# A change to a kernel

A Trainium2 kernel in raw Bass. Each change is traced through the code before it is run; then its result is given, and at the end why.

## The inputs

From the reference program:

~~~python
D_MODEL = 1024
BATCH = 1
SEQ = 256
DEPTH = 2
MLA_HEADS = 6
MLA_Q_RANK = 384
MLA_KV_RANK = 256
MLA_NOPE = 64
MLA_ROPE = 32
MLA_QK = MLA_NOPE + MLA_ROPE
MLA_V = 64
DIFF_HEADS = 4
DIFF_QK = 64
DIFF_V = 2 * DIFF_QK
GQA_HEADS = 6
GQA_KV_HEADS = 2
GQA_GROUP = GQA_HEADS // GQA_KV_HEADS
GQA_DIM = 64
GRID_W = 64
Q_BLOCK = 128
ROPE_THETA = 10000.0
EPS = 1e-6
FFN_HIDDEN = -(-(8 * D_MODEL) // (3 * 256)) * 256
IN_SIZES = [
    MLA_Q_RANK, MLA_KV_RANK, MLA_ROPE,
    DIFF_HEADS * 2 * DIFF_QK, DIFF_HEADS * 2 * DIFF_QK, DIFF_HEADS * DIFF_V,
    GQA_HEADS * GQA_DIM, GQA_KV_HEADS * GQA_DIM, GQA_KV_HEADS * GQA_DIM,
]
IN_WIDTH = sum(IN_SIZES)
IN_OFFSETS = [int(v) for v in np.cumsum(IN_SIZES)[:-1]]
MIX_WIDTH = MLA_HEADS * MLA_V + DIFF_HEADS * DIFF_V + GQA_HEADS * GQA_DIM
POOL_GROUPS = 4
POOL_WINDOWS = (2, 4, 8, 16)
POOL_WIDTH = 3 * D_MODEL // 8
POOL_GROUP_DIM = POOL_WIDTH // POOL_GROUPS
CONV_WIDTH = 3 * D_MODEL // 8
HEAD_DIM = 64
CONV_K = 3
def setup_inputs(seed=0):
    out = dict(first_inputs(seed))
    for name, value in second_inputs(seed + 1).items():
        if name != "x":
            out[name + "_2"] = value
    return out
def setup_inputs(seed=0):
    import zlib
    import numpy as np
    out = dict(_drawn_inputs(seed))
    spreads = {}
    factors = {'mla_q_norm': 8.0,
     'mla_kv_norm': 8.0,
     'mla_q_gain': 8.0,
     'mla_k_gain': 8.0,
     'diff_q_gain': 2.79,
     'diff_out_gain': 2.895,
     'gqa_q_gain': 8.0,
     'gqa_k_gain': 8.0,
     'norm_mix_pre_2': 3.499,
     'norm_mix_post_2': 5.174,
     'pool_scale_2': 4.071,
     'norm_mem_pre_2': 5.235,
     'norm_mem_post_2': 5.22,
     'norm_memkv_2': 3.581,
     'norm_ffn_pre_2': 3.696,
     'norm_ffn_post_2': 5.362}
    for name, (base, spread) in spreads.items():
        noise = np.random.default_rng([zlib.crc32(name.encode()), seed]).standard_normal(out[name].shape)
        drawn = base * np.exp(spread * noise) if base else spread * noise
        out[name] = __import__('jax').numpy.asarray(drawn.astype(out[name].dtype))
    for name, factor in factors.items():
        out[name] = (out[name] * factor).astype(out[name].dtype)
    return out
~~~

## The kernel

This version passes the check below. Parts that the changes do not touch are left out, as marked.

~~~python
import math
from contextlib import ExitStack
import numpy as np
import concourse.bass as bass
from concourse import mybir
F32 = mybir.dt.float32
F32R = mybir.dt.float32r
I32 = mybir.dt.int32
ALU = mybir.AluOpType
ACT = mybir.ActivationFunctionType
AX = mybir.AxisListType
P = 128
DM = 1024
T = 256
QT = T // P
DEPTH = 2
KD = DM // P
EPS = 1e-6
PAIR = 2 * T
MLA_H, MLA_QR, MLA_KVR, NOPE, ROPE, MLA_V = 6, 384, 256, 64, 32, 64
MLA_QK = NOPE + ROPE
DIF_H, DIF_D = 4, 64
DIF_V = 2 * DIF_D
GQA_H, GQA_KV, GQA_D = 6, 2, 64
GRID_W = 64
FF = -(-(8 * DM) // (3 * 256)) * 256
KF = FF // P
# ... lines 28 to 33 left out
C_GK = C_GQ + GQA_H * GQA_D
C_GV = C_GK + GQA_KV * GQA_D
POOLS = (2, 4, 8, 16)
NP_ = len(POOLS)
# ... lines 38 to 41 left out
NG = len(DILS)
DH, DHD = 4, 64
AW = NG * DH * DHD
# ... lines 45 to 50 left out
PI = math.pi
# ... lines 52 to 59 left out
def turn(pairs):
# ... lines 61 to 65 left out
def constants():
    cols = {}
    def put(name, a):
        full = np.zeros((P, a.shape[1]), np.float32)
        full[: a.shape[0]] = a
        cols[name] = full
# ... lines 72 to 107 left out
    at, n = {}, 0
    for k, a in cols.items():
        at[k] = (n, n + a.shape[1])
        n += a.shape[1]
    return at, np.ascontiguousarray(np.concatenate(list(cols.values()), 1))
class Stream:
# ... lines 114 to 123 left out
    def cut(self):
# ... lines 125 to 131 left out
        for source, row, cols, (c, o, rows, width) in self.blocks:
# ... lines 133 to 138 left out
    def __init__(self, name, stream, source, operand, cols, rows, feature=True, cut=False, slot=0, part=None):
        self.name, self.operand, self.feature, self.part = name, operand, feature, part
# ... lines 141 to 147 left out
def first_jobs(stream):
    jobs = {}
    def job(name, *a, **k):
        jobs[name] = Job(name, stream, *a, **k)
    def cols(first, tiles, w=P):
        return [[(first + i * w, w)] for i in range(tiles)]
    full = even(KD)
    job("cq0", "w_in", "x", cols(0, 2), full, cut=True)
    job("cq1", "w_in", "x", cols(256, 1), full)
    job("ckv", "w_in", "x", cols(C_KV, 2), full)
    job("dq0", "w_in", "x", cols(C_DQ, 2), full)
    job("kr", "w_in", "x", [[(C_KR - NOPE, MLA_QK)]], full)
    for name, first in (("dk0", C_DK), ("g0", C_GQ), ("g1", C_GQ + T), ("dq1", C_DQ + T), ("dk1", C_DK + T)):
# ... lines 161 to 180 stand in the diff
        job(f"up{i}", "w_gate_up", "x2", cols(FF + i * T, 2), full)
    for i in range(4):
        job(f"down{i}", "w_down", "h", cols(i * T, 2), even(KF))
        if i < 2:
            stream.cut()
    return jobs
def second_jobs(stream):
    jobs = {}
    def job(name, *a, **k):
        jobs[name] = Job(name, stream, *a, **k)
    def cols(first, tiles, w=P):
        return [[(first + i * w, w)] for i in range(tiles)]
# ... lines 193 to 203 stand in the diff
    job("bxb2", "w_in_2", "x", [[(bx + 2 * P, P)], [(bb + 2 * P, P)]], full)
# ... lines 205 to 210 stand in the diff
                job(f"pool{g}", "pool_w_2", "pooled", [], [])
                jobs[f"pool{g}"].tiles = [[(n,) + stream.add("pool_w_2", n * PG, PG, [(0, PG)])] for n in (2 * g, 2 * g + 1)]
        job(f"gate{i}", "w_in_2", "x", cols(gates + i * T, 2), full)
# ... lines 214 to 242 left out
    at, n = {}, 0
    for name, c in gain_columns(block):
        at[name] = n
# ... lines 246 to 248 left out
    at, n = gain_places(block)
# ... lines 250 to 269 left out
class Signals:
    def __init__(self, ctx, nc, known, before=None, layers=1):
        self.ctx, self.nc, self.known, self.before, self.layers = ctx, nc, known or {}, before, layers
        self.sems = before.sems if before else {}
        self.marks, self.credit, self.last, self.writing, self.layer = {}, {}, {}, None, 0
    def sem(self, what):
        if what not in self.sems:
            self.sems[what] = self.ctx.enter_context(self.nc.semaphore(what))
        return self.sems[what]
    def mark(self, what, key=0):
        keys = self.marks.setdefault(what, [])
        assert (key not in keys) == (self.layer == 0), (what, key)
        if self.layer == 0:
            keys.append(key)
        self.last[self.writing] = what, key
        return self.sem(what), 1
# ... lines 286 to 292 left out
    def at(self, layer, what, key=0):
        keys = self.known.get(what, [key])
        return self.sem(what), layer * len(keys) + keys.index(key) + 1 + self.start(what)
    def a_layer_before(self, layer, what, key=0):
        keys = self.known.get(what, [key])
        return self.sem(what), (layer - 1) * len(keys) + keys.index(key) + 1 + self.start(what)
# ... lines 299 to 302 left out
def transformer(nc, known, stream_a, jobs_a, stream_b, jobs_b, const_at,
                x_in, mem_in, pos_in, w_a, w_b, gains_a, gains_b, consts, out):
    ctx = ExitStack()
    with ctx:
        A = Signals(ctx, nc, known and known[0], layers=DEPTH)
        A.credit = {"raw_free": RAW, "split_free": SPLIT, "x_new": 2 * KD // 2}
        B = Signals(ctx, nc, known and known[1], before=A, layers=DEPTH)
# ... lines 310 to 313 left out
        def place(name, cols, dt=F32, at=None):
# ... lines 315 to 373 left out
        a1 = Area(arena)
# ... lines 375 to 384 left out
        CC = a1.place("latent", (5, T))
        MH = a1.place("mix_hi", (10, T), F32R)
        ML = a1.place("mix_lo", (10, T), F32R)
# ... lines 388 to 390 left out
        HH = a2.place("hidden_hi", (KF, T), F32R)
        HL = a2.place("hidden_lo", (KF, T), F32R)
# ... lines 393 to 407 left out
        PAD = 16
        PIN = place("pool_in", (NP_, PAD + T), F32, yat)
# ... lines 410 to 413 left out
        PW = g1.place("pool_window0", (NP_, PAD + T))
        PW2 = g1.place("pool_window1", (NP_, PAD + T))
# ... lines 416 to 436 left out
        bank = [ctx.enter_context(nc.psum_tensor(f"bank{i}", [P, PAIR], F32)) for i in range(BANKS)]
# ... lines 438 to 450 left out
        class Plan:
# ... lines 452 to 467 left out
            def chunk_range(self, first, last):
                return set(range(self.jobs[first].tiles[0][0][1], self.last_chunk(last) + 1))
            def last_chunk(self, name):
                return self.jobs[name].tiles[-1][-1][1]
        def split_hi(pl, act, l, upto):
            s = pl.s
            while pl.hi_next < min(upto + 1, pl.stream.chunks):
# ... lines 475 to 481 left out
                nc.scalar.activation(whi[c % SPLIT][:, 0:n], raw[c % RAW][:, 0:n], ACT.Copy).then_inc(*s.mark("weights_hi", c))
                pl.hi_next += 1
        def split_lo(pl, dve, l, upto):
            s = pl.s
            while pl.lo_next < min(upto + 1, pl.stream.chunks):
                c = pl.lo_next
                n = pl.stream.used[c]
                if c not in pl.of_pool:
                    dve.wait_ge(*s.at(l, "weights_hi", c))
                    nc.vector.tensor_tensor(wlo[c % SPLIT][:, 0:n], raw[c % RAW][:, 0:n],
                                            whi[c % SPLIT][:, 0:n].bitcast(F32), ALU.subtract).then_inc(*s.mark("raw_free", c))
                pl.lo_next += 1
        def pool_lo(pl, pool, l, upto):
            s = pl.s
            while pl.pool_next <= upto:
                c = pl.pool_next
                pl.pool_next += 1
                if c in pl.of_pool:
                    n = pl.stream.used[c]
                    pool.wait_ge(*s.at(l, "weights_hi", c))
                    nc.gpsimd.tensor_tensor(wlo[c % SPLIT][:, 0:n], raw[c % RAW][:, 0:n],
                                            whi[c % SPLIT][:, 0:n].bitcast(F32), ALU.subtract).then_inc(*s.mark("raw_free_pool", c))
# ... lines 504 to 507 left out
        def scalar_next_chunks(pl, act, l):
            after, m = next_layer(pl, l)
# ... lines 510 to 515 left out
        def pool_next_chunks(pl, pool, l):
            after, m = next_layer(pl, l)
# ... lines 518 to 565 left out
        def products(pl, pe, l, name):
# ... lines 567 to 572 left out
            first = True
            for t, tile in enumerate(job.tiles):
                for k, (slot, c, o, rows, width) in enumerate(tile):
# ... lines 576 to 578 left out
                    if (job.operand, slot) not in pl.ready:
                        pe.wait_ge(*s.at(l, *ready(slot)))
# ... lines 581 to 592 left out
                    else:
                        for m in range(QT):
                            dst = score_bank[m][:, :] if name in WIDE else ps[:, m * width:(m + 1) * width]
                            first = k == 0 if name in WIDE else first
# ... lines 597 to 601 left out
                            first = False
                    if o + width == pl.stream.used[c]:
                        pl.unfreed = c
                        if tile is not job.tiles[-1] or not last_k or job.part == "first":
# ... lines 606 to 608 left out
        WIDE = ("v0", "mv")
# ... lines 610 to 682 left out
        def vector_norm_out(pl, dve, l, tag, src, gains, lo, hi):
            s = pl.s
            dve.wait_ge(*s.at(l, "filled", f"{tag}_factor"))
            factor = pl.bank(f"{tag}_factor")[:, 0:T]
# ... lines 687 to 689 left out
            for k in range(KD):
                dve.wait_ge(*s.at(l, "norm_hi", (tag, k)))
                nc.vector.tensor_tensor(lo[:, k, :], Y[:, k, :], hi[:, k, :].bitcast(F32),
                                        ALU.subtract).then_inc(*s.mark("norm_lo", (tag, k)))
        def scalar_norm_out(pl, act, l, tag, hi):
            s = pl.s
            src = MR if tag == "mem" else Y
            for k in range(KD):
                act.wait_ge(*s.at(l, "norm_n", (tag, k)))
                nc.scalar.activation(hi[:, k, :], src[:, k, :], ACT.Copy).then_inc(*s.mark("norm_hi", (tag, k)))
        sum_bank, spread_bank = turn_bank
        def scalar_front(pl, act, l, tag, i, gains, ready):
# ... lines 702 to 706 left out
            for k in (2 * i, 2 * i + 1):
                nc.scalar.activation(XH[:, k, :], X[:, k, :], ACT.Copy, scale=gains(k)).then_inc(*s.mark("norm_hi", (tag, k)))
# ... lines 709 to 711 left out
        def vector_front(pl, dve, l, tag, i, gains):
            s = pl.s
            for k in (2 * i, 2 * i + 1):
                dve.wait_ge(*s.at(l, "norm_hi", (tag, k)))
                nc.vector.scalar_tensor_tensor(out=XL[:, k, :], in0=X[:, k, :], scalar=gains(k), in1=XH[:, k, :].bitcast(F32),
                                               op0=ALU.mult, op1=ALU.subtract).then_inc(*s.mark("norm_lo", (tag, k)))
# ... lines 718 to 727 left out
        def vector_mean(pl, dve, l, tag):
# ... lines 729 to 731 left out
            if pl.number == 0 and tag == "n1":
                mean = sum_bank[:, 0:4].rearrange("p (a n) -> p a n", a=1).to_broadcast([P, 2, 4])
                nc.vector.tensor_scalar(two(NEPS[:, :]), mean, EPS / DM, EPS * EPS, ALU.mult, ALU.add).then_inc(*s.mark("scaled_eps"))
# ... lines 735 to 753 left out
        class Heads:
# ... lines 755 to 764 left out
            def factor(self, n):
# ... lines 766 to 854 left out
        def scalar_turned(pl, act, l, h, n):
# ... lines 856 to 862 left out
            nc.scalar.activation(h.probs_t[:, :, :], two(h.turned[:, :]), ACT.Copy).then_inc(*s.mark("head_probs_t", u))
# ... lines 864 to 888 left out
        qk_jobs = [("dq0", 0, "dif", P), ("dk0", 4, "dif", P), ("g0", 8, "gqa", P), ("g1", 10, "gqa", P),
                   ("dq1", 2, "dif", P), ("dk1", 6, "dif", P)]
        qk_jobs += [(f"uk{i}", 18 + 2 * i, "mla", MLA_QK) for i in range(3)] + [(f"uq{i}", 12 + 2 * i, "mla", MLA_QK) for i in range(3)]
# ... lines 892 to 897 stand in the diff
        order_a += [("latent", 0), ("job", "dk0"), ("turn", "dq0"), ("spread", "latent"), ("job", "g0"), ("turn", "dk0"),
# ... lines 899 to 915 stand in the diff
        n = KF // 2 - 1
        order_a += [("ffn_hi", n - 1), ("ffn_in", n), ("ffn_lo", n - 1), ("ffn_out", n), ("ffn_hi", n), ("ahead", f"up{n}"), ("ffn_lo", n)]
        order_a += [("job", "down0"), ("root_table", "down")] + [("job", f"down{i}") for i in range(1, 4)]
        def free_a(name):
            if name in ("cq0", "cq1", "ckv"):
# ... lines 921 to 939 left out
        for kind, name in order_a:
# ... lines 941 to 948 left out
            elif kind == "spread_keys":
                uses_a.append((f"{name}_factor", ("qk_rope", name)))
            elif kind == "lambda":
                uses_a.append(("lam_sum", ("lam_exp", 0)))
            elif kind == "dif_sum":
                uses_a.append(("dif_sum", ("dif_root", 0)))
            elif kind == "dif_spread":
                uses_a += [("dif_factor0", ("dif_n", 0)), ("dif_factor1", ("dif_n", 1))]
# ... lines 957 to 965 stand in the diff
        def factor_of(name, tile, half):
            i = QK_NAMES.index(name)
            return HFACT[:, i, 4 * tile + half:4 * tile + half + 3:2]
        def dif_pair(h):
            halves = [slice(c * 64, c * 64 + 64) for c in range(2)]
            return {"qk": [(QK[r, h, :], QK[r, 4 + h, :]) for r in halves],
                    "factor": [factor_of(f"dq{h // 2}", h % 2, c) for c in range(2)],
# ... lines 973 to 1026 left out
        def vector_pair_in(dve, l, i):
            s = A
            p = i - 3
            if DIF_H <= p < PAIRS:
                dve.wait_ge(*s.at(l, "mix_hi", p))
                nc.vector.tensor_tensor(ML[:, p, :], out_bank[:, 0:T], MH[:, p, :].bitcast(F32), ALU.subtract).then_inc(*s.mark("mix_lo", p))
            if i < PAIRS:
                if i >= 1:
                    dve.wait_ge(*s.at(l, "pair_exp", 2 * i - 1))
                for c in range(2):
# ... lines 1037 to 1040 left out
                    nc.vector.tensor_tensor(top, top, pairs_a[i]["factor"][c], ALU.mult).then_inc(*s.mark("pair_max", 2 * i + c))
# ... lines 1042 to 1061 left out
        def scalar_pair_out(act, l, i):
# ... lines 1063 to 1074 left out
            if 0 <= p < PAIRS:
# ... lines 1076 to 1078 left out
                for dst, src in zip(PTA, turned_of(p)):
                    ins = nc.scalar.activation(dst[:, :, :], two(src[:, :]), ACT.Copy)
                ins.then_inc(*s.mark("pair_probs_t", p))
            p = i - 2
            if 0 <= p < PAIRS:
                act.wait_ge(*s.at(l, "pair_heads", p))
                if p < DIF_H:
# ... lines 1086 to 1092 stand in the diff
                   "mla_q_gain": (ROW[:, 46:47], MLA_QK ** -0.5)}
        def tensor_a(pe, l):
            A.layer = l
# ... lines 1096 to 1099 left out
            for kind, name in order_a:
# ... lines 1101 to 1119 left out
                    nc.tensor.matmul(ps[:, 0:2], ones[0:DIF_D, :], ROW[0:DIF_D, 40:42], start=True, stop=True).then_inc(*s.mark("filled", "lam_sum"))
# ... lines 1121 to 1124 left out
                elif kind == "latent":
                    ps = start_use(pl, pe, l, "latent_sum")
                    pe.wait_ge(*s.at(l, "latent_sq", "ckv"))
# ... lines 1128 to 1145 left out
                                     QK[0:rows, at:at + 2, :].rearrange("p a n -> p (a n)"),
                                     start=True, stop=True).then_inc(*s.mark("filled", f"{name}_turn"))
                elif kind == "pair_in":
# ... lines 1149 to 1155 stand in the diff
                elif kind == "dif_sum":
                    ps = start_use(pl, pe, l, "dif_sum")
                    pe.wait_ge(*s.at(l, "dif_sq", DIF_H - 1))
                    for o in range(DIF_H * QT):
                        ins = nc.tensor.matmul(ps[:, 2 * o:2 * o + 2], SQ[:, 4 + o // QT, (o % QT) * P:(o % QT + 1) * P], ones[:, 0:2],
                                               start=True, stop=True)
                    ins.then_inc(*s.mark("filled", "dif_sum"))
                elif kind == "dif_spread":
# ... lines 1164 to 1182 left out
        def scalar_hidden(act, l, i):
            s = A
            act.wait_ge(*s.at(l, "hidden", i))
            nc.scalar.activation(HH[:, 2 * i:2 * i + 2, :], hid(i), ACT.Copy).then_inc(*s.mark("hidden_hi", i))
        def vector_gate(dve, l, i):
            s = A
            dve.wait_ge(*s.at(l, "filled", f"gate{i}"))
            if i >= 1:
                dve.wait_ge(*s.at(l, "gated", i - 1))
            nc.vector.tensor_tensor(two(PART[:, :]), two(plan_a.bank(f"gate{i}")[:, :]), twice(RB), ALU.mult).then_inc(*s.mark("gate_in", i))
        def vector_hidden(dve, l, i):
# ... lines 1194 to 1201 left out
            dve.wait_ge(*s.at(l, "filled", f"up{i}"))
# ... lines 1203 to 1205 left out
        def vector_hidden_lo(dve, l, i):
            s = A
            dve.wait_ge(*s.at(l, "hidden_hi", i))
            for t in range(2):
                nc.vector.tensor_tensor(HL[:, 2 * i + t, :], hid(i)[:, t, :], HH[:, 2 * i + t, :].bitcast(F32), ALU.subtract)\
                  .then_inc(*s.mark("hidden_lo", 2 * i + t))
        def scalar_a(act, l):
# ... lines 1213 to 1216 left out
            for kind, name in order_a:
# ... lines 1218 to 1228 left out
                        scalar_front_squares(pl, act, l, name, i)
                elif kind == "mean":
                    scalar_mean(pl, act, l, name)
# ... lines 1232 to 1238 stand in the diff
                if kind == "root_table":
                    load_root_table(name)
                if kind == "job":
# ... lines 1242 to 1245 left out
                    if name in ("cq0", "cq1", "ckv"):
# ... lines 1247 to 1249 left out
                        nc.scalar.activation(CC[:, a:b, :], src, ACT.Copy).then_inc(*s.mark("latent_raw", name))
# ... lines 1251 to 1291 left out
                elif kind == "keys":
                    act.wait_ge(*s.at(l, "qk_rope", "g1"))
                    for kv in range(2):
                        for half in range(2):
                            ins = nc.scalar.activation(KS[half * 64:half * 64 + 64, kv, :], QK[kv * 64:kv * 64 + 64, 11, :], ACT.Copy)
# ... lines 1297 to 1299 left out
                elif kind == "dif_sum":
                    act.wait_ge(*s.at(l, "filled", "dif_sum"))
                    nc.scalar.activation(OROOT[:, :], pl.bank("dif_sum")[:, 0:16], ACT.Sqrt, scale=1.0 / DIF_V, bias=eps_col)\
                      .then_inc(*s.mark("dif_root"))
# ... lines 1304 to 1310 stand in the diff
        def hid(i):
            return two(T1[:, :]) if i % 2 == 0 else two(T2[:, :])
        def vector_a(dve, l):
# ... lines 1314 to 1317 left out
            for kind, name in order_a:
                if kind == "lambda":
                    dve.wait_ge(*s.at(l, "lam_exp"))
                    nc.vector.scalar_tensor_tensor(out=NLAM, in0=ROW[:, 43:44], scalar=gain_a("lambda_init"), in1=ROW[:, 42:43],
                                                   op0=ALU.subtract, op1=ALU.subtract).then_inc(*s.mark("nlam"))
# ... lines 1323 to 1346 left out
                elif kind == "spread":
                    dve.wait_ge(*s.at(l, "filled", "latent_factor"))
                    for k in range(5):
                        g = gain_a("mla_q_norm", k) if k < 3 else gain_a("mla_kv_norm", k - 3)
                        r = pl.bank("latent_factor")[:, (k // 3) * T:(k // 3 + 1) * T]
                        dve.wait_ge(*s.at(l, "latent_raw", ("cq0", "cq0", "cq1", "ckv", "ckv")[k]))
                        nc.vector.scalar_tensor_tensor(out=CC[:, k, :], in0=CC[:, k, :], scalar=g, in1=r, op0=ALU.mult, op1=ALU.mult)\
# ... lines 1354 to 1360 stand in the diff
                    ps = pl.bank(name)
                    if name in ("dv0", "dv1", "gv", "uv0", "uv1"):
                        dst = {"gv": GV[:, :, :], "dv0": DV[:, :, 0:T], "dv1": DV[:, :, T:PAIR],
                               "uv0": MV[:, :, 0:T], "uv1": MV[:, :, T:MLA_H * MLA_V]}[name]
                        w = {"gv": P, "uv1": P}.get(name, T)
# ... lines 1366 to 1437 left out
                elif kind == "dif_out":
                    for j in range(2):
                        dve.wait_ge(*s.at(l, "dif_hi", j))
                        nc.vector.tensor_tensor(ML[:, 2 * j:2 * j + 2, :], Y[:, 2 * j:2 * j + 2, :], MH[:, 2 * j:2 * j + 2, :].bitcast(F32),
                                                ALU.subtract).then_inc(*s.mark("dif_lo", j))
            split_lo(pl, dve, l, stream_a.chunks)
        gb, _ = gain_places(1)
# ... lines 1445 to 1458 stand in the diff
        for i in range(4):
            order_b += [("job", f"ma{i}")] + ([("merge", i - 1)] if i else []) + [("job", f"mb{i}"), ("job", f"mc{i}")]
        order_b.append(("merge", 3))
        order_b += [("job", "out0"), ("squares", "mem"), ("job", "out1"), ("adds", "mem"), ("job", "out2"), ("norm", "mem"),
                    ("spread", "mem"), ("job", "out3"), ("job", "mk0"), ("norm", "p1"), ("spread", "p1"), ("split", "mk1"),
                    ("squares", "n2"), ("job", "mk1"), ("adds", "n2"), ("job", "mv"), ("norm", "n2"), ("spread", "n2"),
# ... lines 1465 to 1504 left out
        for kind, name in order_b:
# ... lines 1506 to 1509 left out
            elif kind == "job" and name not in WIDE:
                uses_b.append((name, free_b(name)))
            elif kind == "turn":
                uses_b.append((f"{name}_turn", ("qk_t2", name)))
        plan_b = Plan(1, B, stream_b, jobs_b, uses_b, {
            "x": (XH, XL, lambda k: ("norm_lo", ("n1", k))), "x2": (XH, XL, lambda k: ("norm_lo", ("n2", k))),
            "x3": (XH, XL, lambda k: ("norm_lo", ("n3", k))), "mem": (MNH, MNL, lambda k: ("norm_lo", ("mem", k))),
            "pooled": (PH, PL, lambda k: ("pooled_lo", k // 2)), "pool": (PH, PL, lambda k: ("pool_lo", k // 2)),
# ... lines 1518 to 1524 stand in the diff
        def dil_tiles(m):
            return m + 1
# ... lines 1527 to 1532 left out
        def tensor_dil_scores(pe, l, i):
            s = B
            h, m = D_STEPS[i]
            if i == 0:
                pe.wait_ge(*s.at(l, "qk_rope", "k2"))
                pe.wait_ge(*s.at(l, "values", "v0"))
# ... lines 1539 to 1556 left out
        def tensor_dil_values(pe, l, i):
# ... lines 1558 to 1560 left out
            if i == 0:
                pe.wait_ge(*s.at(l, "values", "v1"))
# ... lines 1563 to 1669 left out
        def scalar_memo(pl, act, l, u):
            s = B
            act.wait_ge(*s.at(l, "head_heads", u))
            nc.scalar.activation(OMH[:, u, :], mix_bank[u % 2][:, 0:T], ACT.Copy).then_inc(*s.mark("memo_hi", u))
# ... lines 1674 to 1691 left out
        def scalar_hidden2(act, l, i):
            s = B
            act.wait_ge(*s.at(l, "hidden", i))
            nc.scalar.activation(HH2[:, 2 * i:2 * i + 2, :], hid(i), ACT.Copy).then_inc(*s.mark("hidden_hi", i))
        def vector_up(dve, l, i):
# ... lines 1697 to 1700 left out
            nc.vector.tensor_tensor(two(PART[:, :]), two(plan_b.bank(f"ua{i}")[:, :]), twice(RB), ALU.mult).then_inc(*s.mark("up_in", i))
# ... lines 1702 to 1724 left out
        def vector_hidden2_lo(dve, l, i):
            s = B
            dve.wait_ge(*s.at(l, "hidden_hi", i))
            for t in range(2):
                nc.vector.tensor_tensor(HL2[:, 2 * i + t, :], hid(i)[:, t, :], HH2[:, 2 * i + t, :].bitcast(F32), ALU.subtract)\
                  .then_inc(*s.mark("hidden_lo", 2 * i + t))
        def scalar_b(act, l):
# ... lines 1732 to 1735 left out
            for kind, name in order_b:
# ... lines 1737 to 1757 left out
                elif kind == "merge":
                    act.wait_ge(*s.at(l, "merged", name))
                    nc.scalar.activation(XH[:, 2 * name:2 * name + 2, :], T_of(name), ACT.Copy, scale=0.5).then_inc(*s.mark("merged_hi", name))
# ... lines 1761 to 1771 left out
                elif kind == "job":
# ... lines 1773 to 1778 left out
                    if name in QK_B:
                        at = qk_at(name)
                        act.wait_ge(*s.at(l, "filled", name))
                        nc.scalar.activation(QKB[:, at:at + 2, :], two(ps[:, :]), ACT.Copy).then_inc(*s.mark("qk_raw", name))
                    elif name in ("a0", "a1"):
                        g = 2 * int(name[1])
                        act.wait_ge(*s.at(l, "filled", name))
                        if name == "a0":
                            act.wait_ge(*s.at(l, "pool_pad"))
                        nc.scalar.activation(PIN[0:PG, g:g + 2, PAD:], two(ps[0:PG, :]), ACT.Copy).then_inc(*s.mark("pool_in", name))
                    elif name in ("bx01", "bxb2", "bb01"):
                        act.wait_ge(*s.at(l, "filled", name))
                        if name == "bx01":
                            nc.scalar.activation(ZB[:, 0:2, :], two(ps[:, :]), ACT.Copy).then_inc(*s.mark("conv_in", name))
                        elif name == "bb01":
                            nc.scalar.activation(BB[:, 0:2, :], two(ps[:, :]), ACT.Copy).then_inc(*s.mark("conv_in", name))
                        else:
                            nc.scalar.activation(ZB[:, 2, :], ps[:, 0:T], ACT.Copy)
                            nc.scalar.activation(BB[:, 2, :], ps[:, T:PAIR], ACT.Copy).then_inc(*s.mark("conv_in", name))
                    elif name.startswith("pool"):
# ... lines 1799 to 1806 left out
                        nc.scalar.activation(PH[0:PG, 2 * j:2 * j + 2, :], PIN[0:PG, 2 * j:2 * j + 2, PAD:], ACT.Copy).then_inc(*s.mark("pool_hi", j))
                    elif name.startswith("gate"):
                        i = int(name[4:])
                        act.wait_ge(*s.at(l, "gate_in", i))
                        nc.scalar.activation(GT[:, 2 * i:2 * i + 2, :], GT[:, 2 * i:2 * i + 2, :], ACT.Tanh, scale=0.5).then_inc(*s.mark("gate", i))
                    elif name.startswith("out") or name.startswith("mo") or name.startswith("down"):
                        scalar_y(pl, act, l, name)
                    elif name.startswith("mk") or name.startswith("mq"):
# ... lines 1815 to 1817 left out
                        nc.scalar.activation(dst[:, 2 * i:2 * i + 2, :], two(ps[:, :]), ACT.Copy, scale=sc).then_inc(*s.mark("mem_qk", name))
# ... lines 1819 to 1825 left out
                    split_hi(pl, act, l, pl.last_chunk(name) + 3)
                elif kind == "prepare":
                    for q in range(2):
                        act.wait_ge(*s.at(l, "pooled"))
                        nc.scalar.activation(PH[0:PG, 2 * q:2 * q + 2, :], PIN[0:PG, 2 * q:2 * q + 2, PAD:], ACT.Copy)\
                          .then_inc(*s.mark("pooled_hi", q))
                    nc.scalar.activation(CH[:, :, :], ZB[:, :, :], ACT.Copy).then_inc(*s.mark("conv_hi"))
                elif kind == "dilated":
                    a, b, c = dil_phase(name)
                    if a is not None:
                        scalar_dil_exp(act, l, a)
                    if b is not None:
                        scalar_dil_turned(act, l, b)
                    if c is not None and c % 4 == 3:
                        o = c // 4
                        act.wait_ge(*s.at(l, "dil_heads", c))
                        nc.scalar.activation(OH[:, o, :], out_bank[:, 0:T], ACT.Copy).then_inc(*s.mark("dil_hi", o))
# ... lines 1843 to 1847 left out
        def vector_post(pl, dve, l, tag):
            s = pl.s
            dve.wait_ge(*s.at(l, "filled", f"{tag}_factor"))
            factor = pl.bank(f"{tag}_factor")[:, 0:T].rearrange("p (a n) -> p a n", a=1).to_broadcast([P, 2, T])
            pairs = KD // 2
            for i in range(pairs + 1):
                if i < pairs:
                    y = Y[:, 2 * i:2 * i + 2, :]
                    nc.vector.tensor_tensor(y, y, factor, ALU.mult).then_inc(*s.mark("norm_n", (tag, i)))
# ... lines 1857 to 1860 left out
        def vector_b(dve, l):
# ... lines 1862 to 1865 left out
            for kind, name in order_b:
# ... lines 1867 to 1880 left out
                elif kind == "front":
                    tag, i = name
                    vector_front(pl, dve, l, tag, i, lambda k: gain_b("norm_mix_pre_2" if tag == "n1" else "norm_ffn_pre_2", k))
                elif kind == "mean":
# ... lines 1885 to 1890 stand in the diff
                    vector_taps(dve, l, name)
                elif kind == "ffn_out":
                    vector_hidden2(dve, l, name)
# ... lines 1894 to 1902 left out
                elif kind == "job":
                    split_lo(pl, dve, l, pl.last_chunk(name) + 2)
                    if name in WIDE:
                        vector_wide(pl, dve, l, name, VB if name == "v0" else MVB)
                        continue
                    ps = pl.bank(name)
# ... lines 1909 to 1917 stand in the diff
                        i = int(name[4:])
                        dve.wait_ge(*s.at(l, "filled", name))
                        nc.vector.tensor_tensor(GT[:, 2 * i:2 * i + 2, :], two(ps[:, :]), twice(RB), ALU.mult).then_inc(*s.mark("gate_in", i))
                    elif name in ("bc01", "bc2"):
                        a, b = (0, 2) if name == "bc01" else (2, 3)
                        dve.wait_ge(*s.at(l, "filled", name))
                        dve.wait_ge(*s.at(l, "conv_in", "bb01"))
# ... lines 1925 to 1928 left out
                    elif name.startswith("pool"):
                        j = int(name[4:])
                        dve.wait_ge(*s.at(l, "pool_hi", j))
                        nc.vector.tensor_tensor(PL[0:PG, 2 * j:2 * j + 2, :], PIN[0:PG, 2 * j:2 * j + 2, PAD:],
                                                PH[0:PG, 2 * j:2 * j + 2, :].bitcast(F32), ALU.subtract).then_inc(*s.mark("pool_lo", j))
                    elif free_b(name)[0] == "branch":
                        b, i = "abc".index(name[1]), int(name[2])
                        dve.wait_ge(*s.at(l, "filled", name))
                        if b == 0 and i == 0:
                            dve.wait_ge(*s.at(l, "gate", 11))
# ... lines 1939 to 1959 left out
                elif kind == "prepare":
                    for q in range(2):
                        dve.wait_ge(*s.at(l, "pooled_hi", q))
                        nc.vector.tensor_tensor(PL[0:PG, 2 * q:2 * q + 2, :], PIN[0:PG, 2 * q:2 * q + 2, PAD:],
                                                PH[0:PG, 2 * q:2 * q + 2, :].bitcast(F32), ALU.subtract).then_inc(*s.mark("pooled_lo", q))
                    dve.wait_ge(*s.at(l, "conv_hi"))
                    nc.vector.tensor_tensor(CL[:, :, :], ZB[:, :, :], CH[:, :, :].bitcast(F32), ALU.subtract).then_inc(*s.mark("conv_lo"))
# ... lines 1967 to 1993 left out
        def vector_pool(dve, l):
            s = B
            dve.wait_ge(*s.at(l, "pool_in", "a1"))
            rows = RB[0:PG, :].rearrange("p (a n) -> p a n", a=1).to_broadcast([PG, NP_, T])
            nc.vector.tensor_tensor(PIN[0:PG, :, PAD:], PIN[0:PG, :, PAD:], rows, ALU.mult).then_inc(*s.mark("pool_scaled_in"))
# ... lines 1999 to 2001 left out
            for n in range(NP_):
# ... lines 2003 to 2009 left out
                nc.vector.tensor_scalar(MEAN[0:PG, n, 16:], dst[0:PG, n, PAD + 16:], 1.0 / POOLS[n], None, ALU.mult)\
                  .then_inc(*s.mark("mean", n))
            dve.wait_ge(*s.at(l, "mean", NP_ - 1))
            nc.vector.tensor_tensor(PIN[0:PG, :, PAD:], MEAN[0:PG, :, :], PIN[0:PG, :, PAD:], ALU.subtract).then_inc(*s.mark("pooled"))
        def vector_conv(dve, l):
            s = B
            dve.wait_ge(*s.at(l, "conv_z", "bc2"))
# ... lines 2017 to 2030 left out
            nc.vector.tensor_tensor(ZB[:, :, :], CONV[:, :, :], BB[:, :, :], ALU.mult).then_inc(*s.mark("conv_y"))
# ... lines 2032 to 2060 left out
        def vector_angles(dve):
# ... lines 2062 to 2074 left out
            parts, rest = [], 2.0 * PI
            for bits in (6, 14, 22):
                part = math.floor(rest * 2.0 ** bits) / 2.0 ** bits
# ... lines 2078 to 2151 left out
def kernel(**inputs):
# ... lines 2153 to 2167 left out
    for _ in range(2):
        nc = _bacc.Bacc("TRN2", target_bir_lowering=False, num_devices=1)
        args = [nc.dram_tensor(f"in_{n}", v.shape, mybir.dt.from_np(v.dtype), kind="ExternalInput").ap() for n, v in arrays.items()]
        args.append(nc.dram_tensor("out", (P, KD, T), F32, kind="ExternalOutput").ap())
# ... lines 2172 to 2175 left out
~~~

## The check

Each version is built for the chip and then run in the instruction-level simulator with its race detector on. The run must end, and the outputs must be finite and agree with the reference within bounds. A version can fail by a data race, a semaphore race, a deadlock, NaN or inf, wrong values, a read of memory that it has not written, or a refusal by the build. The simulator fills memory that was never written with NaN and refuses most reads of bytes that still belong to an earlier tile. The race detector takes semaphore waits and drains, with what follows from them, as order. Queue order serves between TensorE's matmuls and transposes, except in the row-tile case below; on another engine it does not order a compute instruction's write after an earlier compute instruction's read, whatever the distance. It also counts as data races, when nothing orders them, two engines on one PSUM bank and 32-partition quadrant, reads included; two matmuls from different row tiles of one tiling mode into one bank and quadrant; and two Pool instructions in which different Q7 cores both read or both write the same 16 partitions, the cores being counted from each operand's start partition. A wait on an engine's compute instruction covers its earlier compute instructions. Most reads of SBUF or PSUM bytes last written under another tensor's name are refused, padding included.

## Change 1, to the kernel above

~~~diff
--- before.py
+++ after.py
@@ -161,20 +161,24 @@
         job(name, "w_in", "x", cols(first, 2), full)
     for i in range(2):
         job(f"dv{i}", "w_in", "x", [[(C_DV + i * T, T)]], full, feature=False)
-    for i in range(3):
+    def up_keys(i):
         job(f"uk{i}", "mla_w_ukv", "ckv", [[(h * P, MLA_QK)] for h in (2 * i, 2 * i + 1)], even(2))
+    up_keys(0)
+    up_keys(1)
+    job("gv", "w_in", "x", [[(C_GV, GQA_KV * GQA_D)]], full, feature=False)
+    up_keys(2)
     for i in range(3):
         job(f"uq{i}", "mla_w_uq", "cq", cols(2 * i * MLA_QK, 2, MLA_QK), even(3))
-    job("gv", "w_in", "x", [[(C_GV, GQA_KV * GQA_D)]], full, feature=False)
     for i, hs in enumerate((range(0, 4), range(4, 6))):
         job(f"uv{i}", "mla_w_ukv", "ckv", [[(h * P + NOPE, MLA_V) for h in hs]], even(2), feature=False)
     mix = [(384 + i * P, P) for i in range(4)] + [(896 + i * P, P) for i in range(3)] + [(i * P, P) for i in range(3)]
     stream.cut()
+    early = (6, 7, 8)
     for i in range(3):
-        job(f"part{i}", "w_o", "mix", cols(i * T, 2), mix[:7], part="first")
+        job(f"part{i}", "w_o", "mix", cols(i * T, 2), mix[:early[i]], part="first")
+    job("o3", "w_o", "mix", cols(3 * T, 2), mix)
     for i in range(3):
-        job(f"o{i}", "w_o", "mix", cols(i * T, 2), mix[7:], slot=7, part="rest")
-    job("o3", "w_o", "mix", cols(3 * T, 2), mix)
+        job(f"o{i}", "w_o", "mix", cols(i * T, 2), mix[early[i]:], slot=early[i], part="rest")
     stream.cut()
     for i in range(KF // 2):
         job(f"gate{i}", "w_gate_up", "x2", cols(i * T, 2), full, cut=i == 0)
@@ -193,11 +197,9 @@
     full = even(KD)
     bx, bb, bc = CW, 2 * CW, 3 * CW
     q, k, v, gates = 4 * CW, 4 * CW + AW, 4 * CW + 2 * AW, 4 * CW + 3 * AW
-    for i in range(AW // T):
-        job(f"q{i}", "w_in_2", "x", cols(q + i * T, 2), full, cut=i == 0)
-        job(f"k{i}", "w_in_2", "x", cols(k + i * T, 2), full)
-    job("v0", "w_in_2", "x", [[(v, PAIR)]], full, feature=False)
-    job("v1", "w_in_2", "x", [[(v + PAIR, AW - PAIR)]], full, feature=False)
+    job("q0", "w_in_2", "x", cols(q, 2), full, cut=True)
+    job("k0", "w_in_2", "x", cols(k, 2), full)
+    job("q1", "w_in_2", "x", cols(q + T, 2), full)
     for i in range(2):
         job(f"a{i}", "w_in_2", "x", cols(2 * i * PG, 2, PG), full)
     job("bx01", "w_in_2", "x", cols(bx, 2), full)
@@ -205,6 +207,11 @@
     job("bb01", "w_in_2", "x", cols(bb, 2), full)
     job("bc01", "w_in_2", "x", cols(bc, 2), full)
     job("bc2", "w_in_2", "x", cols(bc + 2 * P, 1), full)
+    job("k1", "w_in_2", "x", cols(k + T, 2), full)
+    job("q2", "w_in_2", "x", cols(q + 2 * T, 2), full)
+    job("k2", "w_in_2", "x", cols(k + 2 * T, 2), full)
+    job("v0", "w_in_2", "x", [[(v, PAIR)]], full, feature=False)
+    job("v1", "w_in_2", "x", [[(v + PAIR, AW - PAIR)]], full, feature=False)
     for i in range(12):
         if i == 2:
             for g in range(2):
@@ -892,6 +899,7 @@
         QK_NAMES = [q[0] for q in qk_jobs]
         ROOTS = {"early": (0, 4), "late": (4, 6), "mla": (6, 12)}
         ROOTS_OF = {name: g for g, (a, b) in ROOTS.items() for name in QK_NAMES[a:b]}
+        LATENT = (0, 1, 2, 7, 8)
         PAIRS = DIF_H + GQA_H // 2 + MLA_H // 2
         order_a = [("first_chunks", 0)] + [("front", ("n1", i)) for i in range(4)] + [("squares", "n1")]
         order_a += [("job", "cq0"), ("job", "cq1"), ("adds", "n1"), ("job", "ckv"), ("mean", "n1"), ("job", "dq0"), ("factor", "n1"), ("job", "kr")]
@@ -899,17 +907,15 @@
                     ("job", "g1"), ("turn", "g0"), ("job", "dq1"), ("turn", "g1"), ("roots", "early"), ("job", "dk1"), ("turn", "dq1"),
                     ("spread_keys", "dk0"), ("spread_keys", "g1"), ("pair_in", 0), ("turn", "dk1"), ("roots", "late"), ("lambda", 0)]
         inside = {3: [("turn", "uk0"), ("turn", "uk1")], 4: [("turn", "uk2"), ("turn", "uq0")], 5: [("turn", "uq1"), ("turn", "uq2")]}
-        after = {0: [("job", "dv0"), ("spread_keys", "dk1")], 1: [("job", "dv1"), ("keys", 0)], 2: [("job", "uk0"), ("job", "uk1")],
+        inside.update({6: [("spread_keys", "uk0"), ("spread_keys", "uk1"), ("spread_keys", "uk2")], 7: [("dif_spread", 0)], 12: [("root_table", "o"), ("job", "o3")]})
+        after = {0: [("job", "dv0"), ("spread_keys", "dk1")], 1: [("job", "dv1"), ("keys", 0)], 2: [("job", "uk0"), ("job", "uk1"), ("job", "gv")],
                  3: [("job", "uk2"), ("job", "uq0")], 4: [("job", "uq1"), ("job", "uq2")],
-                 5: [("job", "gv"), ("job", "uv0"), ("job", "uv1"), ("dif_sum", 0), ("roots", "mla")],
-                 6: [("spread_keys", "uk0"), ("spread_keys", "uk1"), ("spread_keys", "uk2"), ("dif_spread", 0)], 7: [("dif_out", 0)],
-                 9: [("job", "part0")], 10: [("job", "part1")], 11: [("job", "part2")]}
+                 5: [("dif_sum", 0), ("roots", "mla"), ("job", "uv0")], 6: [("job", "uv1")], 7: [("dif_out", 0)],
+                 8: [("job", "part0")], 9: [("job", "part1")], 10: [("job", "part2")]}
         for i in range(PAIRS + 3):
             order_a += ([("pair_in", i)] if i else []) + inside.get(i, []) + [("pair_out", i)] + after.get(i, [])
-        order_a += [("root_table", "o"), ("job", "o0")]
-        for i in range(1, 4):
-            order_a += [("job", f"o{i}"), ("front", ("n2", i - 1))]
-        order_a += [("front", ("n2", 3)), ("job", "gate0"), ("adds", "n2"), ("job", "up0"), ("mean", "n2"), ("job", "gate1"), ("factor", "n2"),
+        order_a += [("job", "o0"), ("front", ("n2", 3)), ("job", "o1"), ("front", ("n2", 0)), ("job", "o2"), ("front", ("n2", 1)),
+                    ("front", ("n2", 2)), ("job", "gate0"), ("adds", "n2"), ("job", "up0"), ("mean", "n2"), ("job", "gate1"), ("factor", "n2"),
                     ("ffn_in", 0), ("job", "up1"), ("ffn_out", 0)]
         for i in range(2, KF // 2):
             order_a += [("job", f"gate{i}"), ("ffn_hi", i - 2), ("ffn_in", i - 1), ("job", f"up{i}"), ("ffn_lo", i - 2), ("ffn_out", i - 1)]
@@ -957,9 +963,9 @@
         plan_a = Plan(0, A, stream_a, jobs_a, uses_a, {
             "x": (XH, XL, lambda k: ("norm_lo", ("n1", k))), "x2": (XH, XL, lambda k: ("norm_lo", ("n2", k))),
             "cq": (MH, ML, lambda k: ("latent_lo", k)),
-            "ckv": (MH[:, 3:5, :], ML[:, 3:5, :], lambda k: ("latent_lo", 3 + k)),
+            "ckv": (MH[:, 7:9, :], ML[:, 7:9, :], lambda k: ("latent_lo", 3 + k)),
             "mix": (MH, ML, lambda k: ("dif_lo", k // 2) if k < DIF_H else ("mix_lo", k)),
-            "h": (HH, HL, lambda k: ("hidden_lo", k))}, ("gate", "up"))
+            "h": (HH, HL, lambda k: ("hidden_lo", k))}, ("gate", "up", "o3"))
         plan_a.of_pool = {0, 1} | plan_a.chunk_range("dk0", "part2")
         for i in range(3):
             plan_a.at[f"o{i}"] = plan_a.at[f"part{i}"]
@@ -1086,7 +1092,7 @@
                     nc.scalar.activation(Y[:, p, :], out_bank[:, 0:T], ACT.Copy, scale=DOUT).then_inc(*s.mark("dif_raw", p))
                     nc.scalar.activation(SQ[:, 4 + p, :], out_bank[:, 0:T], ACT.Square).then_inc(*s.mark("dif_sq", p))
                 else:
-                    if p == DIF_H:
+                    if p == DIF_H + GQA_H // 2:
                         act.wait_ge(*s.at(l, "filled", "uv1"))
                     nc.scalar.activation(MH[:, p, :], out_bank[:, 0:T], ACT.Copy).then_inc(*s.mark("mix_hi", p))
         Q_GAINS = {"diff_q_gain": (ROW[:, 44:45], DIF_D ** -0.5), "gqa_q_gain": (ROW[:, 45:46], GQA_D ** -0.5),
@@ -1149,7 +1155,7 @@
                     tensor_pair_in(pe, l, name)
                 elif kind == "pair_out":
                     tensor_pair_out(pe, l, name)
-                    if name == PAIRS + 2:
+                    if name == PAIRS:
                         for c in range(2):
                             ring_free[BANKS + c] = s.at(l, "pair_exp", 2 * PAIRS - 2 + c)
                         ring_free[BANKS + 2] = s.at(l, "mix_lo", PAIRS - 1)
@@ -1232,7 +1238,7 @@
                 elif kind == "spread":
                     for k in range(5):
                         act.wait_ge(*s.at(l, "latent_n", k))
-                        nc.scalar.activation(MH[:, k, :], CC[:, k, :], ACT.Copy).then_inc(*s.mark("latent_hi", k))
+                        nc.scalar.activation(MH[:, LATENT[k], :], CC[:, k, :], ACT.Copy).then_inc(*s.mark("latent_hi", k))
                 if kind == "lambda":
                     act.wait_ge(*s.at(l, "filled", "lam_sum"))
                     nc.scalar.activation(ROW[:, 42:44], pl.bank("lam_sum")[:, 0:2], ACT.Exp).then_inc(*s.mark("lam_exp"))
@@ -1304,7 +1310,7 @@
                 elif kind == "dif_out":
                     for j in range(2):
                         act.wait_ge(*s.at(l, "dif_n", j))
-                        act.wait_ge(*s.at(l, "filled", "uv1"))
+                        act.wait_ge(*s.at(l, "filled", "uq2"))
                         nc.scalar.activation(MH[:, 2 * j:2 * j + 2, :], Y[:, 2 * j:2 * j + 2, :], ACT.Copy).then_inc(*s.mark("dif_hi", j))
             split_hi(pl, act, l, stream_a.chunks)
         KRQ = a1.place("k_rope_squares", (1, T))
@@ -1354,7 +1360,7 @@
                           .then_inc(*s.mark("latent_n", k))
                     for k in range(5):
                         dve.wait_ge(*s.at(l, "latent_hi", k))
-                        nc.vector.tensor_tensor(ML[:, k, :], CC[:, k, :], MH[:, k, :].bitcast(F32), ALU.subtract)\
+                        nc.vector.tensor_tensor(ML[:, LATENT[k], :], CC[:, k, :], MH[:, LATENT[k], :].bitcast(F32), ALU.subtract)\
                           .then_inc(*s.mark("latent_lo", k))
                 elif kind == "job":
                     split_lo(pl, dve, l, pl.last_chunk(name) + 2)
@@ -1445,14 +1451,13 @@
         def gain_b(name, k=0, rows=P):
             return GB[0:rows, B.layer, gb[name] + k:gb[name] + k + 1]
         order_b = [("first_chunks", 0)] + [("front", ("n1", i)) for i in range(4)] + [("squares", "n1")]
-        order_b += [("job", "q0"), ("adds", "n1"), ("job", "k0"), ("mean", "n1"), ("job", "q1"), ("factor", "n1"), ("turn", "q0"), ("job", "k1"), ("turn", "k0"),
-                    ("job", "q2"), ("turn", "q1"), ("job", "k2"), ("turn", "k1"), ("job", "v0"), ("turn", "q2"), ("job", "v1"), ("turn", "k2"),
-                    ("job", "a0"), ("job", "a1"), ("job", "bx01"), ("job", "bxb2"), ("job", "bb01"), ("job", "bc01"), ("job", "bc2")]
+        order_b += [("job", "q0"), ("adds", "n1"), ("job", "k0"), ("mean", "n1"), ("job", "q1"), ("factor", "n1"), ("turn", "q0"), ("job", "a0"), ("turn", "k0"),
+                    ("job", "a1"), ("turn", "q1"), ("job", "bx01"), ("job", "bxb2"), ("job", "bb01"), ("job", "bc01"), ("job", "bc2"),
+                    ("job", "k1"), ("job", "q2"), ("turn", "k1"), ("job", "k2"), ("turn", "q2"), ("job", "v0"), ("turn", "k2"), ("job", "v1")]
+        order_b.insert(order_b.index(("job", "q2")), ("prepare", 0))
         for i in range(12):
             if i == 2:
                 order_b += [("job", "pool0"), ("job", "pool1")]
-            if i == 1:
-                order_b.append(("prepare", 0))
             order_b.append(("job", f"gate{i}"))
             if i < 11:
                 order_b.append(("dilated", i))
@@ -1518,7 +1523,7 @@
             "conv": (CH, CL, lambda k: ("conv_lo", 0)), "dil": (OH, OL, lambda k: ("dil_lo", k)),
             "merged": (XH, XL, lambda k: ("merged_lo", k // 2)), "memo": (OMH, OML, lambda k: ("memo_lo", k)),
             "h": (HH2, HL2, lambda k: ("hidden_lo", k))}, ("ua", "ub"))
-        plan_b.of_pool = {0, 1} | plan_b.chunk_range("a0", "gate1")
+        plan_b.of_pool = {0, 1} | plan_b.chunk_range("a0", "k1")
         for first, last in (("ma0", "mc3"),):
             plan_b.of_pool |= {c for c in plan_b.chunk_range(first, last) if c % 2}
         D_STEPS = [(h, m) for h in range(DH) for m in range(QT)]
@@ -1885,6 +1890,10 @@
                     vector_mean(pl, dve, l, name)
                 elif kind == "factor":
                     vector_factor(pl, dve, l, name)
+                    if name == "n1":
+                        nc.vector.memset(PIN[:, :, 0:PAD], 0.0)
+                        nc.vector.memset(PW[:, :, 0:PAD], 0.0)
+                        nc.vector.memset(PW2[:, :, 0:PAD], 0.0).then_inc(*s.mark("pool_pad"))
                 elif kind == "ffn_in":
                     vector_up(dve, l, name)
                 elif kind == "ffn_taps":
@@ -1909,9 +1918,6 @@
                     if name == "v1":
                         dve.wait_ge(*s.at(l, "filled", name))
                         vector_values(dve, l, VB[:, :, PAIR:], lambda m: ps[:, m * T:(m + 1) * T], T).then_inc(*s.mark("values", name))
-                        nc.vector.memset(PIN[:, :, 0:PAD], 0.0)
-                        nc.vector.memset(PW[:, :, 0:PAD], 0.0)
-                        nc.vector.memset(PW2[:, :, 0:PAD], 0.0).then_inc(*s.mark("pool_pad"))
                     elif name == "a1":
                         vector_pool(dve, l)
                     elif name.startswith("gate"):
~~~

### Trace

1. The hunks in order.
- first_jobs: `gv` moves after `uk1`; the parts take `mix[:6]`, `mix[:7]`, `mix[:8]`; `o3` comes before `o0`.
- second_jobs: `k1`, `q2`, `k2`, `v0`, `v1` move behind `bc2`.
- `LATENT = (0, 1, 2, 7, 8)` is new.
- order_a: spreads, `dif_spread`, `uv0`, `uv1`, parts, `o3` and n2 fronts move.
- plan_a: `ckv` is read from `MH[:, 7:9]`; `o3` joins the jobs with `gate` and `up`.
- scalar_pair_out: the `uv1` wait moves from p=4 to p=7.
- tensor_a: the `ring_free` entries are set at pair_out 10.
- scalar_a and vector_a: latent writes go through `LATENT`; `dif_out` waits for `uq2`.
- order_b: `a0` to `bc2` come early, and `prepare` stands before `q2`.
- plan_b: the Pool chunk range is `a0` to `k1`.
- vector_b: the three pad memsets move from `v1` to `factor n1`.

2. Do the streamed weights still match the use order in A? The stream gives uk0, uk1, gv, uk2, uq0-2, uv0, uv1, part0-2, o3, o0, o1, o2. order_a gives uk0, uk1, gv (after 2), uk2, uq0 (3), uq1, uq2 (4), uv0 (5), uv1 (6), parts (8, 9, 10), o3 (12), o0, o1, o2. The two lists agree.

3. Latent slots. ACT writes `MH[:, LATENT[k], :]` for k=0..4, that is slots 0, 1, 2, 7, 8, and DVE subtracts the same slots. `cq` reads 0..2. `ckv` reads 7 and 8 with `latent_lo` 3 and 4. Who overwrites them? `dif_out` writes slots 0..3 after `filled uq2`, which covers the `cq` readers. The GQA mixes p=4..6 touch slots 4..6, which no latent occupies now. At p=7 ACT waits for `filled uv1`, the last `ckv` reader, and `ML[:, 7]` follows `mix_hi 7`. PE reaches `uv1` in step 6, while ACT needs it in pair_out 9, so no cycle arises. The slots are safe.

4. Partial sums. part0 reads slots 0..5. `mix_lo p` is made in the DVE's pair_in p+3, so `mix_lo 5` comes at pair_in 8, before part0 on every queue. part1 needs `mix_lo 6` (pair_in 9), and part2 needs `mix_lo 7` (pair_in 10). `dif_lo` comes from step 7. The rest jobs start at slots 6, 7, 8 with the matching row lists. No row is lost or doubled.

5. Can o3 deadlock? It needs `mix_lo 9`, made in the DVE's pair_in 12, which follows ACT's `mix_hi 9` in pair_out 11 (p=i-2). o3 stands after pair_in 12 in the common order. Its bank comes from a ring whose extra entries carry `pair_exp` 18 and 19 and `mix_lo 9`, all obtainable by then. The choice of bank is in left-out lines. Nothing printed forms a cycle.

6. n2 fronts run 3, 0, 1, 2. `at` uses the recorded key order, so a wait for one key counts correctly. Whether `adds` waits for the highest k or for the last mark is left out, so that stays open.

7. Spreads inside 6 and 7. `roots mla` stands at the end of step 5, before the three key spreads, and pair_in 7 follows them. `dif_spread` follows `dif_sum`, and ACT's `dif_out` waits `dif_n`. These hold.

8. B stream order: q0, k0, q1, a0, a1, bx01, bxb2, bb01, bc01, bc2, k1, q2, k2, v0, v1. order_b has the same list.

9. The moved memsets. DVE writes `PIN[:, :, 0:PAD]`, `PW` and `PW2` in `factor n1`, and `pool_pad` is marked by the last one. ACT waits `pool_pad` in `a0`, which comes later in the list, so no cycle. PIN sits at `yat`. The earlier use feeds X, then the fronts, whose `norm_hi` DVE has waited for in `vector_front`. Who else shares PW's bytes is not printed.

10. The moved `prepare`. The list is now bb01, bc01, bc2, k1, prepare, q2. Formerly `prepare` stood after `gate0` and `dilated 0`. The ACT code:
`act.wait_ge(*s.at(l, "pooled"))` twice with the PH copies, then
`nc.scalar.activation(CH[:, :, :], ZB[:, :, :], ACT.Copy)`.
Who writes ZB last? `vector_conv` does, on DVE: `tensor_tensor(ZB[:, :, :], CONV[:, :, :], BB[:, :, :], ALU.mult).then_inc(*s.mark("conv_y"))`. ACT's `prepare` has no wait on `conv_y`. Does `pooled` cover it? `pooled` is marked in `vector_pool`, run from job `a1`. `vector_conv` first waits `conv_z bc2`, so it ends well after. A wait on `pooled` covers only DVE instructions before it.

11. What ordered it before? ACT's job `gate0` executed `act.wait_ge(*s.at(l, "gate_in", i))` with i=0. DVE marks `gate_in 0` after the convolution, so the wait covered `conv_y`. That wait now comes after `prepare`.

12. Does k1 supply a replacement? ACT waits `filled k1`, a PE mark. PE for k1 needs `x` slots (`norm_lo`), weight chunks and a free bank. Bank releases by the jobs just before it are `conv_in` from ACT and `conv_z` from DVE, and even `conv_z bc2` precedes the ZB multiply. Chunks from `a0` to `k1` are now split by Pool (`chunk_range("a0", "k1")`), so their `raw_free_pool` is no DVE mark. ACT's own `split_hi` at k1 reaches `last_chunk + 2`; slot reuse there hangs on older chunks, Pool's or PE's. DVE's turn of k1 stands after `prepare`. No printed path leads from `conv_y` to the CH copy.

13. First trip, l=0: DVE is in the taps of `vector_conv` after bc2, while ACT has copied k1 to QKB and reads ZB. DVE multiplies into the same ZB bytes. This is a cross-engine read and write with nothing between. DVE's later CL subtract waits only `conv_hi`, which no longer implies `conv_y` either. If ACT runs first, CH holds z instead of the conv output, but the detector reports the missing order first.

14. Weighing: the A-side moves close on the slot waits, with two places left out (bank choice, n2 adds). The ZB read in `prepare` lost the `gate_in 0` wait that stood for `conv_y`, and nothing printed replaces it. The forecast is a data race on ZB between ACT's CH copy and DVE's final convolution multiply, ahead of any wrong value.

Verdict before the run: it fails with a data race (chance of passing: 12 in 100).

### Result

The version failed with a data race.

~~~text
RaceCondition: Single-core race (core 0)
READ(conv_z_111) without proper synchronization with prior op WRITE(conv_z_111) which is DVE instruction #759, but this READ is only synchronized with DVE instructions through #757.
Prior Instruction I-2718 : DVE TensorTensor wait:S[conv_in]>=3 out=[dt.float32@conv_z_111_set:[[768, 128], [1, 512]]] in=[dt.float32@conv_z_111_set:[[768, 128], [1, 512]], dt.float32@bank2_set:[[512, 128], [1, 512]]] op=AluOpType.mult  update:S[conv_z]++1
Current Instruction I-5569 : ACT Activation out=[dt.float32r@conv_hi_104_set:[[768, 128], [1, 768]]] in=[dt.float32@conv_z_111_set:[[768, 128], [1, 768]], 0, 1, 0] func=ActivationFunctionType.Copy  update:S[conv_hi]++1
~~~

## Trying a fix

Step 10 found it: I-5569 is ACT's `CH` copy. DVE #759, I-2718, is by its 512 columns `bc01`'s product, earlier than `conv_y`; ACT's order reaches #757 only. A wait on `conv_y` before the copy covers both products and the convolution; one on `conv_z` would not.

~~~diff
--- before.py
+++ after.py
@@ -1835,4 +1835,5 @@
                         nc.scalar.activation(PH[0:PG, 2 * q:2 * q + 2, :], PIN[0:PG, 2 * q:2 * q + 2, PAD:], ACT.Copy)\
                           .then_inc(*s.mark("pooled_hi", q))
+                    act.wait_ge(*s.at(l, "conv_y"))
                     nc.scalar.activation(CH[:, :, :], ZB[:, :, :], ACT.Copy).then_inc(*s.mark("conv_hi"))
                 elif kind == "dilated":
~~~

The `conv_y` increment stands on the last write of `ZB`, so the copy follows every DVE write there, and DVE's `CL` subtraction follows through `conv_hi`. The convolution likely runs in DVE's `bc2` turn, before `prepare`, so no cycle should arise. The risk left is a second fault behind this one: the places of `CH`, `CL`, `PH` and the early pads are left out, and earlier writes there may meet older readers. Chance of passing: 77 in 100.

The patched version passed the check.

The pass confirms that one wait on `conv_y` orders the `CH` copy after the DVE writes of `ZB`, with no deadlock; the patched version was not run on a chip. The patch cures the fault. It gives up the unsafe overlap of the copy with the convolution and keeps `prepare` early. The place of the convolution in the `bc2` turn was a guess at left-out lines, marked as likely.

## Why change 1 failed

In the first kernel the copy stood after job `gate0`, where ACT executed `act.wait_ge(*s.at(l, "gate_in", i))`; that wait covered the conv jobs on DVE. By the checker's rule a wait on an engine's compute instruction covers its earlier compute instructions. A chip is exposed as well: the Trainium skill's architecture overview says engines run in parallel and order only through semaphores, so an early ACT would split stale `ZB` data.

The trace in hindsight. Steps 10 to 13 decided it. One correction, to step 14's "between ACT's CH copy and DVE's final convolution multiply": the pair reported first is the `CH` copy and the `bc01` multiply. The final multiply lacked an order for the same reason. Step 7 puts `roots mla` at the end of step 5, but job `uv0` stands after it there; `roots mla` still precedes the three key spreads, so the step's conclusion is unchanged.

The result settles step 12's doubt over bank and chunk reuse: no hidden wait carried ACT far enough along DVE's order. The pass of the patched version closes, for the simulator, the open places of steps 5 (bank choice), 6 (n2 `adds`) and 9 (PW's neighbours), all of which rested on left-out lines. Where `vector_conv` is called is left out as well, so its place in steps 11 and 13 was inferred.

To carry over. When a block is moved earlier in a shared engine order, list for each buffer it reads the last writer, and for each buffer it writes the last writer and readers, with the wait that covered each, including waits in jobs it used to follow.
